# A change to a kernel

A Trainium2 kernel in raw Bass. Each change is traced through the code before it is run; then its result is given, and at the end why.

## The inputs

From the reference program:

~~~python
D_MODEL = 1024
BATCH = 1
SEQ = 1024
DEPTH = 1
N_MIXERS = 2
N_HGRN_LAYERS = (DEPTH + N_MIXERS - 1) // N_MIXERS
N_ATTN_LAYERS = (DEPTH - 1 + N_MIXERS - 1) // N_MIXERS
HGRN_HEAD_DIM = 128
HGRN_HEADS = D_MODEL // HGRN_HEAD_DIM
HGRN_CHUNK = 64
ATTN_HEADS = 16
ATTN_HEAD_DIM = D_MODEL // ATTN_HEADS
DILATED_GROUPS = ((128, 1), (512, 4), (2048, 16))
N_GROUPS = len(DILATED_GROUPS)
ATTN_BLOCK = 128
MLP_HIDDEN = 4 * D_MODEL
NORM_EPS = 1e-6
GRID_W = 64
CTX_LEN = 256
N_FOURIER_GROUPS = 4
FOURIER_GROUP_DIM = 128
FOURIER_WIDTH = N_FOURIER_GROUPS * FOURIER_GROUP_DIM
NA_HEADS = 8
HEAD_DIM = 64
NA_WIDTH = NA_HEADS * HEAD_DIM
IN_WIDTH = FOURIER_WIDTH + 3 * NA_WIDTH
WIN_ROWS = 8
WIN_COLS = 16
N_BRANCHES = 2
D_FF = 4 * D_MODEL
ROPE_THETA = 10000.0
N_MOD = 6
_drawn_inputs = setup_inputs
def setup_inputs(seed=0):
    out = dict(first_inputs(seed))
    for name, value in second_inputs(seed + 1).items():
        if name != "x":
            out[name + "_2"] = value
    return out
def setup_inputs(seed=0):
    import zlib
    import numpy as np
    out = dict(_drawn_inputs(seed))
    spreads = {}
    factors = {'norm_mix': 3.234,
     'norm_mlp': 3.302,
     'norm_final': 3.012,
     'hgrn_out_norm': 4.915,
     'norm1_g_2': 8.0,
     'norm2_g_2': 10.05,
     'q_norm_g_2': 8.0,
     'k_norm_g_2': 8.0,
     'rpb_2': 8.0}
    for name, (base, spread) in spreads.items():
        noise = np.random.default_rng([zlib.crc32(name.encode()), seed]).standard_normal(out[name].shape)
        drawn = base * np.exp(spread * noise) if base else spread * noise
        out[name] = __import__('jax').numpy.asarray(drawn.astype(out[name].dtype))
    for name, factor in factors.items():
        out[name] = (out[name] * factor).astype(out[name].dtype)
    return out
~~~

## The kernel

This version passes the check below. Parts that the changes do not touch are left out, as marked.

~~~python
from contextlib import ExitStack
import numpy as np
import concourse.bass as bass
from concourse import mybir
F = mybir.dt.float32
R = mybir.dt.float32r
U8 = mybir.dt.uint8
ALU = mybir.AluOpType
ACT = mybir.ActivationFunctionType
AX = mybir.AxisListType.X
P = 128
T = 1024
# ... lines 13 to 15 left out
V_MIX, V_MLP, V_FINAL, V_LB, V_ON, V_N1, V_N2, V_C, V_CC, V_BADA = range(0, 80, 8)
V_END = V_BADA + 48
class Queues:
# ... lines 19 to 24 left out
    def mark(self, name):
        self.marks.append((name, len(self.q["tensor"])))
    def sem(self, name):
        if name not in self.sems:
            self.sems[name] = self.ctx.enter_context(self.nc.semaphore("s_" + name))
            self.n[name] = 0
        return self.sems[name]
    def op(self, engine, fn, *waits, sig=True):
        if sig:
            self.sem(engine)
            self.n[engine] += 1
        self.q[engine].append((fn, waits, engine if sig else None, 1))
        return (engine, self.n[engine]) if sig else None
    def dma(self, out, in_, lane, *waits):
        self.sem(lane)
        self.n[lane] += 16
        self.q["sync"].append((lambda e: e.dma_start(out, in_), waits, lane, 16))
        return (lane, self.n[lane])
    def emit(self, engine, e):
        seen = {}
        def wait(w):
            if w is None:
                return
# ... lines 48 to 53 stand in the diff
                seen[name] = value
                e.wait_ge(self.sems[name], value)
        for fn, waits, name, inc in self.q[engine]:
            wait(list(waits))
# ... lines 58 to 60 left out
class Ring:
    def __init__(self, items):
        self.items = items
        self.free = [[] for _ in items]
        self.i = -1
    def get(self):
        self.i = (self.i + 1) % len(self.items)
        return self.items[self.i], self.free[self.i], self.i
    def release(self, i, *tokens):
        self.free[i] = list(tokens)
def run_both(a, b, every=1):
    n = 0
    for _ in a:
# ... lines 74 to 77 left out
        for _ in b:
            pass
def build(nc, xT, vecs, w_in, w_out, m_w1, m_w2, ctxT, w_ada, w_in2, gains, biasE, biasM, w_gate, w_fo, w_ao,
          w_o2, m2_w1, m2_w2, ident_d, masks_d, rope_d, dft_d, cd_d, out, stage=9):
    with ExitStack() as ctx:
        Q = Queues(nc, ctx)
        op, dma = Q.op, Q.dma
        base = 16512
        R1A = base
        HA = R1A + 32768
        WRA = HA + 65536
        WSA = WRA + 8192
        SA = WSA + 32768
        CA = SA + 65536
        def at(name, shape, dt, off):
            return nc.alloc_sbuf_tensor_at(name, shape, dt, offset=off)
# ... lines 94 to 99 left out
        def sa(name, i, dt=F, shape=(P, 1024)):
            return at(name, list(shape), dt, SA + 4096 * i)
        coff = [CA]
        def const(name, shape, dt=F, size=4):
            n = int(np.prod(shape[1:])) * size
            t = at(name, shape, dt, coff[0])
            coff[0] += (n + 31) // 32 * 32
            assert coff[0] <= 229344
            return t
        ident = const("ident", [P, P])
        ones = const("ones", [P, P])
        vec = const("vec", [P, V_END])
# ... lines 112 to 115 left out
        lt = const("lt", [P, 3, 8])
        tot = const("tot", [P, 8])
        csil = const("csil", [P, 8, 2])
# ... lines 119 to 124 stand in the diff
        class Weights:
            def __init__(self):
                self.plan = []
# ... lines 128 to 134 left out
            def pump(self):
                while self.loaded < len(self.plan) and self.loaded < self.taken + 4 and self.released[self.loaded % 4]:
                    n = self.loaded
                    src, a = self.plan[n]
# ... lines 139 to 148 left out
            def get(self, a):
                n = self.taken
                self.taken += 1
                self.pump()
                assert self.loaded > n and self.plan[n][1] == a
                s = n % 4
                v = lambda t: t[:].rearrange("p (a b) -> p a b", a=a)
                return v(Whi[s]), v(Wlo[s]), self.tok[n][0], self.tok[n][1], s
            def release(self, s, tok):
                self.free[s] = [tok]
                self.released[s] = True
                self.pump()
        W = Weights()
        def cols128(w, c0, rows=1024, r0=0):
# ... lines 163 to 203 left out
        def mm(out_, l, r, *waits, start=False, stop=False, sig=False):
            return op("tensor", lambda e: e.matmul(out_, l, r, start=start, stop=stop), *waits, sig=sig)
        def fm_steps(ps, psw, w, kt, Ah, Al, tokh, tokl, m0=0, nw=128):
# ... lines 207 to 225 left out
        def fm_tile(ring, kt, Ah, Al, tokh, tokl, post, w=None, m0=0, release=True):
# ... lines 227 to 233 left out
        def tm_pair(ring, tiles, Ah, Al, tokh, tokl, post):
            ws = [W.get(4), W.get(4)]
            last = None
            for s in range((tiles + 3) // 4):
                ps, psw, i = ring.get()
                nt = min(4, tiles - 4 * s)
                for t in range(nt):
                    o = ps[:, 256 * t:256 * t + 256]
                    c = slice(128 * (4 * s + t), 128 * (4 * s + t) + 128)
                    for k in range(8):
                        wh, wl, th, tl, _ = ws[k // 4]
# ... lines 245 to 247 left out
                        last = mm(o, Al[:, k, c], wh[:, k % 4, :], tokl[k], stop=end, sig=end and t == nt - 1)
                        if k % 2:
                            yield None
# ... lines 251 to 261 stand in the diff
        t_ones = op("vector", lambda e: e.memset(ones[:], 1.0))
        t_eps = op("vector", lambda e: e.memset(eps[:], EPS))
        lbr = vec[:, V_LB:V_LB + 8]
# ... lines 265 to 272 left out
        t_csil = op("vector", lambda e: e.tensor_tensor(csil[:], csil[:], cc, ALU.mult), a)
        class Stats:
            def __init__(self, acc, sq, waits, n=T):
                self.acc, self.sq = acc, sq
                self.sqfree = [list(waits) for _ in sq]
                self.i, self.n = 0, n
                self.tok = list(waits)
            def add(self, x, tok):
                n = self.n
                if self.i == 0:
                    self.tok = [op("scalar", lambda e: e.activation(self.acc[:, :n], x, ACT.Square), tok, self.tok)]
                else:
                    s = self.i % len(self.sq)
                    sq = self.sq[s]
                    a = op("scalar", lambda e: e.activation(sq[:, :n], x, ACT.Square), tok, self.sqfree[s])
                    b = op("vector", lambda e: e.tensor_tensor(self.acc[:, :n], self.acc[:, :n], sq[:, :n], ALU.add),
                           a, self.tok)
                    self.tok = [b]
                    self.sqfree[s] = [b]
                self.i += 1
            def finish(self, ring, rstd, waits, inv=1.0 / 1024):
                ps, psw, i = ring.get()
                n = self.n
                w = min(512, n)
                toks = []
                for c0 in range(0, n, w):
                    c = slice(c0, c0 + w)
                    a = mm(ps[:, c], ones[:], self.acc[:, c], psw, self.tok, t_ones, start=True, stop=True, sig=True)
                    b = op("scalar", lambda e, c=c: e.activation(rstd[:, c], ps[:, c], ACT.Ln, bias=eps[:, 0:1],
                                                                 scale=inv), a, t_eps, waits)
                    d = op("scalar", lambda e, c=c: e.activation(rstd[:, c], rstd[:, c], ACT.Exp, scale=-0.5), b)
                    toks.append(d)
                ring.release(i, toks[-1])
                return toks[-1]
        def split(src, hi, lo, tok, waits, lo_engine="vector"):
            th = op("scalar", lambda e: e.activation(hi, src, ACT.Copy), tok, waits)
            tl = op(lo_engine, lambda e: e.tensor_tensor(lo, src, hi.bitcast(F), ALU.subtract), th, waits)
            return th, tl
        def apply_norm(xk, tok, gain, rstd, rt, tmps, Hh_, Hl_, waits, shift=None, n=T):
            tokh, tokl = [], []
            free = [[] for _ in tmps]
            for k in range(8):
                s = k % len(tmps)
                t = tmps[s]
                a = op("vector", lambda e, k=k, t=t: e.scalar_tensor_tensor(
                    t[:, :n], xk(k), gain(k), rstd[:, :n], ALU.mult, ALU.mult), tok[k], rt, free[s], waits)
                hi, lo = Hh_[:, k, :n], Hl_[:, k, :n]
                if shift is None:
                    th, tl = split(t[:, :n], hi, lo, a, waits, "gpsimd" if k % 2 else "vector")
                else:
                    th = op("scalar", lambda e, k=k, t=t, hi=hi: e.activation(hi, t[:, :n], ACT.Identity,
                                                                              bias=shift(k)), a, waits)
                    tl = op("vector", lambda e, k=k, t=t, hi=hi, lo=lo: e.scalar_tensor_tensor(
                        lo, t[:, :n], shift(k), hi.bitcast(F), ALU.add, ALU.subtract), th, waits)
                free[s] = [th, tl]
                tokh.append(th)
                tokl.append(tl)
            return tokh, tokl, free
# ... lines 331 to 346 left out
        tokh, tokl, fr = apply_norm(lambda k: R1[:, k, :], t_x, col(V_MIX), t2, rt, [t3, kST, St], Hh, Hl, [t_vec])
# ... lines 348 to 350 left out
        B = Ring(psum[2:4])
        A.free = [list(allps.free[0]), list(allps.free[1])]
        B.free = [list(allps.free[2]), list(allps.free[3])]
        c3 = lambda t: t[:].rearrange("p (c m) -> p c m", m=128)
        mring = Ring(Mt)
        free = {n: [] for n in ("q", "P", "Sf", "k", "sg", "acc", "kST", "St", "tot", "V")}
# ... lines 357 to 377 left out
                last_t["P"] = op("vector", lambda e: e.tensor_scalar(Pt[:], Pt[:], oml[:, h:h + 1], lb[:, h:h + 1],
                                                                     ALU.mult, ALU.add), a, t_lb)
# ... lines 380 to 399 left out
        def scan_levels(h):
# ... lines 401 to 442 left out
            tks = op("gpsimd", lambda e: e.tensor_tensor(kS[:], kt_[:], Sf[:], ALU.mult), kw, tk, ts)
# ... lines 444 to 518 left out
        for h in range(8):
            Q.mark("head")
            run_both(head_f(h), tail, 1)
            drain(head_q(h))
# ... lines 523 to 527 left out
        drain(tail)
        h_read = last_t["proj"]
        Q.mark("wout")
        tokh, tokl = [], []
# ... lines 532 to 536 left out
        allps.free = [A.free[0], A.free[1], B.free[0], B.free[1]]
# ... lines 538 to 549 left out
        tx = list(t_x)
        st = Stats(t1, [kST, t3], [free["t1"], free["kST"], free["t3"], free["t2"]])
        for m in range(8):
            drain(fm_tile(allps, 8, Hh, Hl, tokh, tokl, add_tile(m, st, tok=tx)))
        h_read = allps_last = Q.n["tensor"]
        h_read = ("tensor", h_read)
        def mlp(tx, tokh, tokl, waits, st_of, scale=None, done=None):
# ... lines 557 to 566 stand in the diff
                sl = t % 5
                def post(ps, last, ring, i):
# ... lines 569 to 580 stand in the diff
                    w = W.get(4)
                    for mm_ in range(2):
                        m = 2 * j + mm_
                        ps, psw, i = allps.get()
                        for part in range(2):
                            for k in range(4):
                                sl = (4 * c + k) % 5
                                th, tl = at_[4 * c + k]
                                for hf in range(2):
                                    cs = slice(512 * hf, 512 * hf + 512)
# ... lines 591 to 594 left out
                                    else:
                                        last = mm(ps[:, cs], w[0][:, k, ws], al[:, sl, cs], tl, stop=(k == 3),
                                                  sig=(k == 3 and hf == 1))
                        if mm_ == 1:
                            W.release(w[4], last)
                        if m == 7:
# ... lines 601 to 608 stand in the diff
            for t in range(4):
                s1(t)
            for c in range(8):
                if c < 7:
                    s1(4 * c + 4)
                s2(c)
# ... lines 615 to 630 stand in the diff
            st = done["st"]
            rs = sa("rs", 12)
            rt = st.finish(allps, rs, done["relu"])
            st2 = Stats(n1, [n2, n3], [rt, done["relu"]])
            for k in range(8):
                tx[k] = op("vector", lambda e, k=k: e.scalar_tensor_tensor(
                    R1[:, k, :], R1[:, k, :], vec[:, V_FINAL + k:V_FINAL + k + 1], rs[:], ALU.mult, ALU.mult),
                    rt, tx[k])
                if stage > 3:
# ... lines 640 to 662 stand in the diff
            gA = lambda j: (lambda k: modA[:, j, k:k + 1])
            mc = lambda m0, w0=0: (lambda k: mods[:, m0 + k, w0:w0 + 1])
            Q.mark("n2norm")
            rt = st2.finish(allps, rs, tx[7])
            t_sp = [dma(xs_d[k], R1[:, k, :], f"sp{k}", tx[k]) for k in range(8)]
            tokh, tokl, fr = apply_norm(lambda k: R1[:, k, :], tx, gA(0), rs, rt, [n1, n2, n3], Hh, Hl,
                                        [h_read, t_A, st2.sqfree, st2.tok], shift=mc(0))
# ... lines 670 to 679 stand in the diff
            for a in range(2):
                cdt += split(cdr[:, a, :], CD[a][0], CD[a][1], d, n_done)
            tU = []
            ufree = {"f1": n_done, "f2": n_done, "f3": n_done}
            sp_done = [t_sp, x_free]
            def u_post(c0):
                held = {}
                def post(s, ps, last, ring, i):
# ... lines 688 to 690 left out
                    ps0, l0, _, i0 = held[0]
# ... lines 692 to 698 left out
                    for par, (f, t, nm) in enumerate(((f2, b, "f2"), (f3, c, "f3"))):
                        f4 = f[:].rearrange("p (t c) -> p t c", c=256)
                        th, tl = split(f4, U[par][0][:, :, c0:c0 + 256], U[par][1][:, :, c0:c0 + 256], t, sp_done)
                        ufree[nm] = [th, tl]
                        tU.extend([th, tl])
                return post
# ... lines 705 to 715 stand in the diff
                    for g in range(4):
                        o = ps[:, 256 * g:256 * g + 256]
                        gs = slice(128 * g, 128 * g + 128)
                        for k in range(4):
                            mm(o, U[par][0][:, k, gs], w[0][:, k, :], psw, w[2], tU, start=(k == 0))
                            mm(o, U[par][0][:, k, gs], w[1][:, k, :], w[3])
# ... lines 722 to 742 stand in the diff
                tY.extend([th, tl])
# ... lines 744 to 750 stand in the diff
            ctmp = [at(f"ctmp{i}", [P, 256], F, R1A + 12288 + 1024 * i) for i in range(3)]
            hch, hcl = at("hch", [P, 8, 256], R, SA + 8 * 4096), at("hcl", [P, 8, 256], R, SA + 10 * 4096)
# ... lines 753 to 765 stand in the diff
                r.free = [[u_done, tU, cdt] for _ in r.free]
            Q.mark("gate1")
            mf_st = {}
# ... lines 769 to 775 left out
            for m in range(0, 8, 2):
                sigs = []
                for x in range(2):
                    drain(fm_tile(allps, 8, Hh, Hl, tokh, tokl, gate(sigs)))
                w = W.get(4)
                for x in range(2):
                    def post(ps, last, ring, i, x=x):
                        g, a, gi = sigs[x]
                        o, ow, oi = mfr.get()
                        b = op("vector", lambda e: e.tensor_tensor(o[:], g[:], ps[:], ALU.mult), a, last, ow)
                        ring.release(i, b)
                        sgr.release(gi, b)
# ... lines 788 to 813 stand in the diff
                n = nt * 256
                def post(s, ps, last, ring, i):
                    v3 = lambda t: t[:, 0:n].rearrange("p (x c) -> p x c", c=64)
                    b3 = [P, n // 64, 64]
                    ss = small[:, 0:n // 64]
# ... lines 819 to 829 left out
                    src = a1
                    if roped:
# ... lines 832 to 841 left out
                                    t_rope, fre["a3"])
                        c = op("vector", lambda e: e.tensor_tensor(a2[:, 0:n], a2[:, 0:n], a3_[:, 0:n], ALU.add),
                               g, d)
# ... lines 845 to 867 stand in the diff
            for j in range(2):
                drain(tm_pair(allps, 2, hch, hcl, tch, tcl, heads_post(2, 1, kcT, 2 * j, False, ctx_done)))
            for j in range(2):
# ... lines 871 to 876 left out
                drain(tm_pair(allps, 2, hch, hcl, tch, tcl, vpost))
            hc_read = pe_now()
            ctx_att = list(att)
            bias_free = [[y_read], [y_read]]
            bias_t = {}
            def load_bias(h):
                i = h % 2
# ... lines 884 to 890 stand in the diff
                att = []
                drain(tm_pair(allps, 8, Hh, Hl, tokh, tokl, heads_post(4, 0, qT, 0, True, attf["qT"])))
                drain(tm_pair(allps, 8, Hh, Hl, tokh, tokl, heads_post(4, 1, kT, 0, True, attf["qT"])))
                def vpost(s, ps, last, ring, i):
# ... lines 895 to 897 left out
                    ring.release(i, a)
                    att.append(a)
                if half == 0:
# ... lines 901 to 909 stand in the diff
                OR = Ring([psum[3][:, 0:512], psum[3][:, 512:1024]])
                OR.free = [list(allps.free[3]) for _ in range(2)]
                its = [(hh, j) for hh in range(4) for j in (0, 1, 6, 7, 2, 3, 4, 5)]
                state = {}
# ... lines 914 to 928 stand in the diff
                        bias = bm[b][:].rearrange("p a b -> p (a b)")
                    else:
                        i0 = rs_ - 2 * j + 6
                        bias = be[b][:, i0:i0 + 8, :].rearrange("p a b -> p (a b)")
                    pt, pw, pi = pr.get()
# ... lines 934 to 948 stand in the diff
                                                             accum_out=col_(3)), a)
                    state[n] = dict(pt=pt, pi=pi, x=[x1, x2], L=L, rs=rs_, z=z)
                def tr(n):
                    s = state[n]
# ... lines 953 to 970 stand in the diff
                    pr.release(s["pi"], last)
                    o, ow, oi = ptr.get()
                    c1 = op("vector", lambda e: e.tensor_copy(o[:, 0:512], ps[:, 0:512]), first, ow)
# ... lines 974 to 976 left out
                    ptstate["free"] = [c1, c2]
                    s["o"], s["oi"], s["c"] = o, oi, [c1, c2]
                def pv(n):
# ... lines 980 to 1023 stand in the diff
                for n in range(N + 2):
                    if n < N:
                        qk(n)
# ... lines 1027 to 1031 left out
                allps.free = [SR.free[0], SR.free[1], ptstate["free"], [OR.free]]
            a_read = pe_now()
            t_mf = [dma(R1[:, m, :], mf_d[m], f"x{m}", a_read, mf_done, att_t) for m in range(8)]
            Q.mark("gate2")
# ... lines 1036 to 1046 stand in the diff
            tm_ = [None] * 8
            for m in range(0, 8, 2):
                sigs = []
                for x in range(2):
# ... lines 1051 to 1055 left out
                    drain(fm_tile(allps, 8, Hh, Hl, tokh, tokl, gpost))
                w = W.get(4)
                for x in range(2):
                    def post(ps, last, ring, i, mx=m + x, x=x):
                        g, a, gi = sigs[x]
                        o, ow, oi = mr2.get()
# ... lines 1062 to 1068 left out
                    drain(fm_tile(allps, 4, yah, yal, tyh, tyl, post, w=w, m0=128 * x, release=(x == 1)))
# ... lines 1070 to 1081 left out
            for m in range(8):
                drain(fm_tile(allps, 8, Hh, Hl, tokh, tokl, add_tile(m, st, mc(16), tok=tx)))
# ... lines 1084 to 1141 left out
    for par in range(2):
# ... lines 1143 to 1157 left out
def kernel(**inputs):
# ... lines 1159 to 1162 left out
    args = [nc.dram_tensor("in_" + n, a.shape, mybir.dt.from_np(a.dtype), kind="ExternalInput").ap()
            for n, a in arrays.items()]
    args.append(nc.dram_tensor("out_0", (8, 128, 1024), F, kind="ExternalOutput").ap())
# ... lines 1166 to 1169 left out
~~~

## The check

Each version is built for the chip and then run in the instruction-level simulator with its race detector on. The run must end, and the outputs must be finite and agree with the reference within bounds. A version can fail by a data race, a semaphore race, a deadlock, NaN or inf, wrong values, a read of memory that it has not written, or a refusal by the build. The simulator fills memory that was never written with NaN and refuses most reads of bytes that still belong to an earlier tile.

## Change 1, to the kernel above

~~~diff
--- before.py
+++ after.py
@@ -48,6 +48,9 @@
             if isinstance(w, list):
                 for x in w:
                     wait(x)
+                return
+            if isinstance(w, dict):
+                wait(list(w.values()))
                 return
             name, value = w
             if seen.get(name, 0) < value:
@@ -119,6 +122,9 @@
         mods = const("mods", [P, 48, 2])
         modA = const("modA", [P, 3, 8])
         small = const("small", [P, 96])
+        gq = const("gq", [P, 128])
+        spare = coff[0]
+        assert spare + 3328 <= 229344
         psum = [ctx.enter_context(nc.psum_tensor(f"ps{i}", [P, 1024], F)) for i in range(4)]
         xs_d = nc.dram_tensor("xs_scratch", [8, P, T], F, kind="Internal").ap()
         mf_d = nc.dram_tensor("mf_scratch", [8, P, T], F, kind="Internal").ap()
@@ -251,11 +257,16 @@
                 if s == (tiles + 3) // 4 - 1:
                     for w in ws:
                         W.release(w[4], last)
+                flush()
                 post(s, ps, last, ring, i)
         def drain(g):
             for _ in g:
                 pass
         allps = Ring(psum)
+        pending = []
+        def flush():
+            while pending:
+                pending.pop(0)()
         t_id = dma(ident[:], ident_d, "c0")
         t_vec = dma(vec[:], vecs, "c1")
         t_x = [dma(R1[:, k, :], xT[k], f"x{k}") for k in range(8)]
@@ -557,10 +568,11 @@
             ah = at("ah" + ("2" if scale else ""), [P, 5, T], R, SA)
             al = at("al" + ("2" if scale else ""), [P, 5, T], R, SA + 5 * 4096)
             nm = "m2" if scale else "m1"
-            tr = Ring([sa(nm + "r0", 10), sa(nm + "r1", 11)])
-            sr = Ring([sa(nm + "s0", 12), sa(nm + "s1", 13)])
-            for r in (tr, sr):
-                r.free = [list(waits) for _ in r.free]
+            tr = Ring([sa(nm + f"r{i}", 10 + i) for i in range(3)])
+            tr.free = [list(waits) for _ in tr.free]
+            def hook():
+                if done.get("hook"):
+                    next(done["hook"], None)
             afree = [list(waits) for _ in range(5)]
             at_ = {}
             def s1(t):
@@ -569,12 +581,11 @@
                     rl, w1, i1 = tr.get()
                     a = op("scalar", lambda e: e.activation(rl[:], ps[:], ACT.Relu), last, w1)
                     ring.release(i, a)
-                    sq, w2, i2 = sr.get()
-                    b = op("vector", lambda e: e.tensor_tensor(sq[:], rl[:], rl[:], ALU.mult), a, w2)
-                    tr.release(i1, b)
-                    th, tl = split(sq[:], ah[:, sl, :], al[:, sl, :], b, afree[sl])
-                    sr.release(i2, th, tl)
+                    b = op("vector", lambda e: e.tensor_tensor(rl[:], rl[:], rl[:], ALU.mult), a)
+                    th, tl = split(rl[:], ah[:, sl, :], al[:, sl, :], b, afree[sl])
+                    tr.release(i1, th, tl)
                     at_[t] = (th, tl)
+                    hook()
                 drain(fm_tile(allps, 8, Hh, Hl, tokh, tokl, post))
             def s2(c):
                 for j in range(4):
@@ -601,8 +612,12 @@
                             for k in range(4):
                                 afree[(4 * c + k) % 5] = [last]
                         if c == 7 and m == 0:
+                            if done.get("hook"):
+                                drain(done["hook"])
                             done["st"] = st_of()
                         add_tile(m, done.get("st"), scale, tx, final=(c == 7))(ps, last, allps, i)
+                        if c < 7:
+                            hook()
                         if c == 7 and done.get("post"):
                             done["post"](m)
             Q.mark("mlp")
@@ -615,16 +630,50 @@
                 if c < 7:
                     for t in range(4 * c + 5, 4 * c + 8):
                         s1(t)
-            done["relu"] = [x for r in (tr, sr) for f in r.free for x in f]
+            done["relu"] = [tr.free]
         if stage >= 2:
             Q.mark("norm2")
             rt = st.finish(allps, t2, st.sqfree[0])
             tokh, tokl, fr = apply_norm(lambda k: R1[:, k, :], tx, col(V_MLP), t2, rt, [t3, sa("t4", 9), sa("t5", 8)],
                                         Hh, Hl, [h_read, st.sqfree[1], st.sqfree[0]])
-            tn = [tokl[-1], tokl[-2], tokh[-1]]
+            tn = [tokl[-1], tokl[-2], tokl[-3], tokh[-1], tokh[-2]]
             done = {}
             n1, n2, n3 = sa("n1", 14), sa("n2", 15), sa("n3", 13)
-            mlp(tx, tokh, tokl, tn, lambda: Stats(n1, [n2], tn), done=done)
+            mod_t = []
+            def modulations():
+                raws = Ring([n3, n1])
+                raws.free = [[tn, h_read]] * 2
+                afree = [tn, h_read]
+                b3 = vec[:, V_BADA:V_BADA + 48]
+                for part in range(8):
+                    w, c0 = (0, part) if part < 6 else (1, part - 6)
+                    t = afree
+                    for k in range(8):
+                        raw, rw, ri = raws.get()
+                        d = dma(raw[:], w_ada[128 * k:128 * k + 128, 1024 * c0:1024 * c0 + 1024], f"a{ri}", rw)
+                        s_ = csil[:, k, w:w + 1]
+                        if k == 0:
+                            t = op("vector", lambda e, raw=raw, s_=s_: e.tensor_scalar(n2[:], raw[:], s_, None,
+                                                                                      ALU.mult), d, t, t_csil)
+                        else:
+                            t = op("vector", lambda e, raw=raw, s_=s_: e.scalar_tensor_tensor(
+                                n2[:], raw[:], s_, n2[:], ALU.mult, ALU.add), d, t)
+                        raws.release(ri, t)
+                        yield None
+                    yield None
+                    ps, psw, i = allps.get()
+                    for j in range(8):
+                        last = mm(ps[:, j:j + 1], n2[:, 128 * j:128 * j + 128], ones[:, 0:1], psw, t, start=True,
+                                  stop=True, sig=(j == 7))
+                    afree = [last]
+                    m = op("vector", lambda e, ps=ps, c0=c0, w=w: e.tensor_tensor(
+                        mods[:, 8 * c0:8 * c0 + 8, w], ps[:, 0:8], b3[:, 8 * c0:8 * c0 + 8], ALU.add), last)
+                    allps.release(i, m)
+                    mod_t.append(m)
+                done["ada"] = [afree, raws.free]
+                yield None
+            done["hook"] = modulations()
+            mlp(tx, tokh, tokl, tn, lambda: Stats(n1, [n2], [tn, done["ada"]]), done=done)
             h_read = ("tensor", Q.n["tensor"])
         if stage >= 3:
             Q.mark("final")
@@ -640,23 +689,9 @@
                     st2.add(R1[:, k, :], tx[k])
         if stage > 3:
             pe_now = lambda: ("tensor", Q.n["tensor"])
-            araw = [sa(f"araw{i}", i) for i in range(10)]
-            af = [[h_read] for _ in araw]
-            Q.mark("ada")
-            ps, psw, pi = allps.get()
-            for m in range(48):
-                r = m % 10
-                d = dma(araw[r][:].rearrange("p (k c) -> p k c", k=8),
-                        w_ada[:, 128 * m:128 * m + 128].rearrange("(k p) c -> p k c", p=P), f"a{r}", af[r])
-                for k in range(8):
-                    a = mm(ps[:, 2 * m:2 * m + 2], araw[r][:, 128 * k:128 * k + 128], csil[:, k, :], psw, d, t_csil,
-                           start=(k == 0), stop=(k == 7), sig=(k == 7))
-                af[r] = [a]
-            t_mod = op("vector", lambda e, ps=ps: e.tensor_tensor(
-                mods[:], ps[:, 0:96].rearrange("p (m c) -> p m c", c=2),
-                vec[:, V_BADA:V_BADA + 48][:, :, None].broadcast_to([P, 48, 2]), ALU.add), a)
-            allps.release(pi, t_mod)
-            ada_done = a
+            t_mod = mod_t
+            ada_done = mod_t
+            af = []
             for j, (g0, m0, w0) in enumerate(((V_N1, 8, 0), (V_N1, 8, 1), (V_N2, 32, 0))):
                 t_A = op("vector", lambda e, j=j, g0=g0, m0=m0, w0=w0: e.scalar_tensor_tensor(
                     modA[:, j, :], mods[:, m0:m0 + 8, w0], 1.0, vec[:, g0:g0 + 8], ALU.add, ALU.mult), t_mod)
@@ -670,10 +705,11 @@
             x_free = [tokh, tokl]
             U = [[at(f"U{a}{b}", [P, 4, 512], R, R1A + 8192 * (2 * a + b)) for b in range(2)] for a in range(2)]
             Yh, Yl = at("Yh", [P, 4, T], R, SA), at("Yl", [P, 4, T], R, SA + 16384)
-            Z = [[sa(f"Z{a}{b}", 8 + 2 * a + b, R) for b in range(2)] for a in range(2)]
+            Z = [[[sa(f"Z{z}{a}{b}", (8, 12)[z] + 2 * a + b, R) for b in range(2)] for a in range(2)]
+                 for z in range(2)]
             f1, f2, f3 = sa("f1", 12), sa("f2", 13), sa("f3", 14)
-            CD = [[sa(f"CD{b}", 15, R, (P, 4, 128))[:, 2 * b + a, :] for b in range(2)] for a in range(2)]
-            cdr = at("cdr", [P, 2, 128], F, SA + 15 * 4096 + 2048)
+            CD = [[at(f"CD{a}{b}", [P, 128], R, spare + 512 * (2 * a + b))[:] for b in range(2)] for a in range(2)]
+            cdr = at("cdr", [P, 2, 128], F, SA + 8 * 4096)
             n_done = [tokl[-1], tokl[-2], tokl[-3], tokh[-1]]
             d = dma(cdr[:], cd_d, "c3", n_done, ada_done)
             cdt = []
@@ -705,11 +741,14 @@
             Q.mark("U")
             for c0 in (0, 256):
                 drain(tm_pair(allps, 8, Hh, Hl, tokh, tokl, u_post(c0)))
-            zfree = [[], []]
+            zs = Ring([0, 1])
             tY = []
-            y_wait = [ada_done, af]
+            y_wait = [ada_done, af, cdt]
+            zs.free[1] = [ufree]
+            zs.free[0] = [n_done]
             def dft_step(par, j):
                 tz = []
+                zi, zw, _ = zs.get()
                 for cs in range(2):
                     w = W.get(4)
                     ps, psw, i = allps.get()
@@ -722,21 +761,22 @@
                             last = mm(o, U[par][1][:, k, gs], w[0][:, k, :], stop=(k == 3),
                                       sig=(k == 3 and g == 3))
                     W.release(w[4], last)
-                    th, tl = split(ps[:], Z[cs][0][:], Z[cs][1][:], last, [zfree[cs], y_wait])
+                    th, tl = split(ps[:], Z[zi][cs][0][:], Z[zi][cs][1][:], last, [zw, y_wait])
                     allps.release(i, th, tl)
                     tz.append((th, tl))
-                return tz
-            def chan_step(par, j, tz):
+                return zi, tz
+            def chan_step(par, j, ztz):
+                zi, tz = ztz
+                Zz = Z[zi]
                 ps, psw, i = allps.get()
                 for g in range(4):
                     o = ps[:, 256 * g:256 * g + 256]
                     gs = slice(256 * g, 256 * g + 256)
                     for cs in range(2):
-                        mm(o, CD[cs][0], Z[cs][0][:, gs], psw, tz[cs][0], cdt, start=(cs == 0))
-                        mm(o, CD[cs][1], Z[cs][0][:, gs])
-                        last = mm(o, CD[cs][0], Z[cs][1][:, gs], tz[cs][1], stop=(cs == 1), sig=(cs == 1 and g == 3))
-                zfree[0] = [last]
-                zfree[1] = [last]
+                        mm(o, CD[cs][0], Zz[cs][0][:, gs], psw, tz[cs][0], cdt, start=(cs == 0))
+                        mm(o, CD[cs][1], Zz[cs][0][:, gs])
+                        last = mm(o, CD[cs][0], Zz[cs][1][:, gs], tz[cs][1], stop=(cs == 1), sig=(cs == 1 and g == 3))
+                zs.release(zi, last)
                 v = lambda t: t[:].rearrange("p g (n two) -> p g n two", two=2)[:, :, 256 * j:256 * j + 256, par]
                 th, tl = split(ps[:].rearrange("p (g n) -> p g n", g=4), v(Yh), v(Yl), last, [y_wait])
                 allps.release(i, th, tl)
@@ -744,7 +784,10 @@
             Q.mark("dft")
             for par in range(2):
                 for j in range(2):
-                    chan_step(par, j, dft_step(par, j))
+                    tz = dft_step(par, j)
+                    flush()
+                    pending.append(lambda par=par, j=j, tz=tz: chan_step(par, j, tz))
+            flush()
             u_done = pe_now()
             cx = at("cx", [P, 8, 256], F, R1A)
             cacc, csq, crs = (at(n, [P, 256], F, R1A + 8192 + 1024 * i) for i, n in enumerate(("cacc", "csq", "crs")))
@@ -753,13 +796,9 @@
             gnq = at("gnq", [P, 128], F, R1A + 24576 - 512)
             tcx = dma(cx[:], ctxT.rearrange("k p t -> p k t"), "c3", u_done, tU)
             t_g = dma(gnq[:], gains, "c4", u_done, tU)
-            Q.mark("ctxnorm")
             stc = Stats(cacc, [csq], [u_done, tU], n=256)
             for k in range(8):
                 stc.add(cx[:, k, :], tcx)
-            rtc = stc.finish(allps, crs, [u_done, tU])
-            tch, tcl, _ = apply_norm(lambda k: cx[:, k, :], [tcx] * 8, gA(1), crs, rtc, ctmp, hch, hcl,
-                                     [u_done, tU], shift=mc(0, 1), n=256)
             mfr = Ring([sa("mf0", 12), sa("mf1", 13)])
             sgr = Ring([sa("sgr0", 14), sa("sgr1", 15)])
             for r in (mfr, sgr):
@@ -788,26 +827,32 @@
                         mf_st[m + x] = dma(mf_d[m + x], o[:], f"mf{(m + x) % 2}", b)
                         mfr.release(oi, mf_st[m + x])
                     drain(fm_tile(allps, 4, Yh, Yl, [tY] * 4, [tY] * 4, post, w=w, m0=128 * x, release=(x == 1)))
+                if m == 0:
+                    rtc = stc.finish(allps, crs, [u_done, tU])
+                    tch, tcl, _ = apply_norm(lambda k: cx[:, k, :], [tcx] * 8, gA(1), crs, rtc, ctmp, hch, hcl,
+                                             [u_done, tU], shift=mc(0, 1), n=256)
             y_read = pe_now()
             mf_done = [mf_st[6], mf_st[7]]
-            qT = at("qT", [P, 2, T], F, R1A)
-            kT = at("kT", [P, 2, T], F, R1A + 8192)
+            qT = at("qT", [P, 4, T], F, R1A)
+            kT = at("kT", [P, 2, T], F, SA + 12 * 4096)
             Vx = at("Vx", [P, 8, 256], F, R1A + 16384)
             kcT = at("kcT", [P, 4, 256], F, R1A + 24576)
             vc = at("vc", [P, 2, 512], F, R1A + 28672)
-            gq = const("gq", [P, 128])
             rope = at("rope", [P, 2, 8, 64], F, SA)
             a1, a2, a3_ = (sa(n, 1 + i) for i, n in enumerate(("a1", "a2", "a3")))
             ya = at("ya", [P, 4, T], F, SA + 8 * 4096)
-            be = [at(f"be{i}", [P, 14, 64], F, SA + (4 + i) * 4096) for i in range(2)]
-            bm = [at(f"bm{i}", [P, 9, 64], F, SA + (6 + i) * 4096) for i in range(2)]
-            pr = Ring([sa("pr0", 12), sa("pr1", 13)])
-            ptr = Ring([sa("pt0", 14), sa("pt1", 15)])
-            for r, src in ((pr, mfr), (ptr, sgr)):
-                r.free = [list(f) for f in src.free]
+            aA = SA + 4 * 4096
+            be = [at(f"be{i}", [P, 14, 64], F, aA + 3584 * i) for i in range(2)]
+            bm = [at(f"bm{i}", [P, 9, 64], F, aA + 7168 + 2304 * i) for i in range(2)]
+            pr = Ring([at("pr0", [P, 832], F, spare), at("pr1", [P, 832], F, aA + 11776)])
+            ptr = Ring([at(f"pt{i}", [P, 896], F, SA + 14 * 4096 + 3584 * i) for i in range(2)])
+            pr.free = [[u_done, y_read]] * 2
+            ptr.free = [[u_done, y_read, mfr.free, sgr.free]] * 2
             ctx_done = [tch, tcl, rtc, stc.tok, stc.sqfree]
             t_gq = op("vector", lambda e: e.tensor_scalar(gq[:, 0:64], gnq[:, 0:64], 0.125, None, ALU.mult), t_g)
             t_gk = op("vector", lambda e: e.tensor_copy(gq[:, 64:128], gnq[:, 64:128]), t_g)
+            t_qz = [op("gpsimd", lambda e: e.memset(qT[64:128, 0:4:2, :], 0.0), ctx_done, u_done),
+                    op("gpsimd", lambda e: e.memset(qT[0:64, 1:4:2, :], 0.0), ctx_done, u_done)]
             t_rope = dma(rope[:], rope_d.rearrange("p two t c -> p two t c"), "c5", y_read)
             fre = {n: [y_read] for n in ("a1", "a2", "a3")}
             def heads_post(nt, which, dst, tile0, roped, dfree):
@@ -845,23 +890,32 @@
                         fre["a1"] = [g, d]
                         fre["a3"] = [c]
                         src = a2
-                    ps2, pw, i2 = ring.get()
-                    for cb in range(2):
-                        for t in range(nt):
-                            l2 = op("tensor", lambda e, cb=cb, t=t: e.transpose(
-                                ps2[:, 128 * (cb * nt + t):128 * (cb * nt + t) + 128],
-                                src[:, 256 * t + 128 * cb:256 * t + 128 * cb + 128], ident[:]), pw, c,
-                                sig=(cb == 1 and t == nt - 1))
-                    if roped:
-                        fre["a2"] = [l2]
-                    else:
-                        fre["a1"] = [l2]
-                        fre["a2"] = [c]
-                    td = op("scalar", lambda e: e.activation(
-                        dst[:, tile0:tile0 + 2, 512 * s:512 * s + 128 * nt],
-                        ps2[:, 0:256 * nt].rearrange("p (cb t) -> p cb t", cb=2), ACT.Copy), l2, dfree)
-                    ring.release(i2, td)
-                    att.append(td)
+                    def later():
+                        ps2, pw, i2 = ring.get()
+                        for cb in range(2):
+                            for t in range(nt):
+                                l2 = op("tensor", lambda e, cb=cb, t=t: e.transpose(
+                                    ps2[:, 128 * (cb * nt + t):128 * (cb * nt + t) + 128],
+                                    src[:, 256 * t + 128 * cb:256 * t + 128 * cb + 128], ident[:]), pw, c,
+                                    sig=(cb == 1 and t == nt - 1))
+                        if roped:
+                            fre["a2"] = [l2]
+                        else:
+                            fre["a1"] = [l2]
+                            fre["a2"] = [c]
+                        tc = slice(512 * s, 512 * s + 128 * nt)
+                        p3 = ps2[:, 0:256 * nt].rearrange("p (cb t) -> p cb t", cb=2)
+                        if which == 0:
+                            td = [op("scalar", lambda e: e.activation(dst[0:64, 0:4:2, tc], p3[0:64], ACT.Copy), l2,
+                                     dfree),
+                                  op("vector", lambda e: e.tensor_copy(dst[64:128, 1:4:2, tc], p3[64:128]), l2,
+                                     dfree)]
+                        else:
+                            td = [op("scalar", lambda e: e.activation(dst[:, tile0:tile0 + 2, tc], p3, ACT.Copy), l2,
+                                     dfree)]
+                        ring.release(i2, *td)
+                        att.extend(td)
+                    pending.append(later)
                 return post
             att = []
             Q.mark("ctxproj")
@@ -884,7 +938,7 @@
                 bias_t[h] = [dma(be[i][:], biasE[h], f"be{i}", bias_free[i]),
                              dma(bm[i][:], biasM[h], f"bm{i}", bias_free[i])]
             tya = []
-            attf = {"qT": [ctx_done, t_gq, t_gk], "O": [y_read]}
+            attf = {"qT": [ctx_done, t_gq, t_gk, u_done, y_read, mfr.free, sgr.free], "O": []}
             Q.mark("dummy")
             for half in range(2):
                 Q.mark("qkv")
@@ -901,9 +955,8 @@
                     load_bias(0)
                     load_bias(1)
                 drain(tm_pair(allps, 8, Hh, Hl, tokh, tokl, vpost))
-                att_t = [list(att), ctx_att]
-                Ob = [sa(f"Ob{half}0", 1), sa(f"Ob{half}1", 2)]
-                of = [[fre["a1"], fre["a2"], fre["a3"], attf["O"]] for _ in Ob]
+                flush()
+                att_t = [list(att), ctx_att, t_qz]
                 SR = Ring(psum[0:2])
                 SR.free = [list(allps.free[0]), list(allps.free[1])]
                 ptfree = list(allps.free[2])
@@ -914,15 +967,15 @@
                 def qk(n):
                     hh, j = its[n]
                     h = 4 * half + hh
-                    cb, pb = hh // 2, 64 * (hh % 2)
+                    cb = hh // 2
                     mid_ = 2 <= j <= 5
                     rs_ = 2 * j - 4 if mid_ else (0 if j < 2 else 8)
                     ps, psw, i = SR.get()
-                    q = qT[pb:pb + 64, cb, 128 * j:128 * j + 128]
-                    mm(ps[:, 0:512], q, kT[pb:pb + 64, cb, 64 * rs_:64 * rs_ + 512], psw, att_t, start=True, stop=True)
-                    if mid_:
-                        mm(ps[:, 512:576], q, kT[pb:pb + 64, cb, 64 * rs_ + 512:64 * rs_ + 576], start=True, stop=True)
-                    last = mm(ps[:, 576:832], q, kcT[pb:pb + 64, 2 * half + cb, :], start=True, stop=True, sig=True)
+                    q = qT[:, hh, 128 * j:128 * j + 128]
+                    k0, na = 64 * rs_, 320 if mid_ else 256
+                    mm(ps[:, 512 - na:512], q, kT[:, cb, k0:k0 + na], psw, att_t, start=True, stop=True)
+                    mm(ps[:, 512:768], q, kT[:, cb, k0 + na:k0 + na + 256], start=True, stop=True)
+                    last = mm(ps[:, 768:1024], q, kcT[:, 2 * half + cb, :], start=True, stop=True, sig=True)
                     L = 576 if mid_ else 512
                     b = h % 2
                     if mid_:
@@ -934,15 +987,15 @@
                     z = 32 + 8 * (n % 4)
                     col_ = lambda c: small[:, z + c:z + c + 1]
                     o4 = state.get(("s", n - 4))
-                    a = op("vector", lambda e: e.tensor_reduce(col_(0), ps[:, 576:832], AX, ALU.max), last, o4)
-                    a = op("vector", lambda e: e.tensor_tensor_reduce(pt[:, 0:L], ps[:, 0:L], bias, 1.0, col_(0),
+                    a = op("vector", lambda e: e.tensor_reduce(col_(0), ps[:, 768:1024], AX, ALU.max), last, o4)
+                    a = op("vector", lambda e: e.tensor_tensor_reduce(pt[:, 0:L], ps[:, 768 - L:768], bias, 1.0, col_(0),
                                                                       ALU.add, ALU.max, col_(1)), a, pw, bias_t[h])
                     if j == 5:
                         bias_free[b] = [a]
                         if h + 2 < 8:
                             load_bias(h + 2)
                     a = op("vector", lambda e: e.tensor_scalar(col_(2), col_(1), -1.0, None, ALU.mult), a)
-                    x2 = op("scalar", lambda e: e.activation(pt[:, 576:832], ps[:, 576:832], ACT.Exp, bias=col_(2),
+                    x2 = op("scalar", lambda e: e.activation(pt[:, L:L + 256], ps[:, 768:1024], ACT.Exp, bias=col_(2),
                                                              accum_out=col_(4)), a, pw)
                     SR.release(i, x2)
                     x1 = op("scalar", lambda e: e.activation(pt[:, 0:L], pt[:, 0:L], ACT.Exp, bias=col_(2),
@@ -953,18 +1006,21 @@
                     hh, j = its[n]
                     ps = psum[2]
                     col_ = lambda c: small[:, s["z"] + c:s["z"] + c + 1]
+                    pt, L = s["pt"], s["L"]
+                    half9 = L == 576
                     a = op("vector", lambda e: e.tensor_tensor(col_(5), col_(3), col_(4), ALU.add), s["x"])
-                    s["r"] = op("vector", lambda e: e.reciprocal(col_(6), col_(5)), a)
-                    pt = s["pt"]
-                    half9 = s["L"] == 576
+                    a = op("vector", lambda e: e.reciprocal(col_(6), col_(5)), a)
+                    a = op("vector", lambda e: e.tensor_scalar(pt[:, 0:L + 256], pt[:, 0:L + 256], col_(6), None,
+                                                               ALU.mult), a)
+                    state[("s", n)] = a
                     for b in range(4):
                         last = op("tensor", lambda e, b=b: e.transpose(ps[:, 128 * b:128 * b + 128],
                                                                        pt[:, 128 * b:128 * b + 128], ident[:]),
-                                  ptstate["free"], s["x"], sig=(b == 3))
+                                  ptstate["free"], a, sig=(b == 3))
                     first = last
                     for b in range(2):
                         last = op("tensor", lambda e, b=b: e.transpose(ps[:, 512 + 128 * b:640 + 128 * b],
-                                                                       pt[:, 576 + 128 * b:704 + 128 * b], ident[:]),
+                                                                       pt[:, L + 128 * b:L + 128 * b + 128], ident[:]),
                                   sig=(b == 1 and not half9))
                     if half9:
                         last = op("tensor", lambda e: e.transpose(ps[0:64, 768:896], pt[:, 512:576], ident[:]))
@@ -980,44 +1036,25 @@
                     s = state.pop(n)
                     hh, j = its[n]
                     h = 4 * half + hh
-                    ob_, ow_, oi_ = OR.get()
-                    O = ob_[:, 0:64]
+                    pb = 64 * (hh % 2)
+                    ob, ow, oi = OR.get()
+                    O = ob[pb:pb + 64, 0:128]
                     t0 = s["rs"] // 2
                     o = s["o"]
                     half9 = s["L"] == 576
                     for b in range(4):
-                        mm(O, o[:, 128 * b:128 * b + 128], Vx[:, t0 + b, 64 * hh:64 * hh + 64], ow_, s["c"],
+                        mm(O, Vx[:, t0 + b, 64 * hh:64 * hh + 64], o[:, 128 * b:128 * b + 128], ow, s["c"],
                            start=(b == 0))
                     for b in range(2):
-                        last = mm(O, o[:, 512 + 128 * b:640 + 128 * b], vc[:, b, 64 * h:64 * h + 64],
+                        last = mm(O, vc[:, b, 64 * h:64 * h + 64], o[:, 512 + 128 * b:640 + 128 * b],
                                   stop=(b == 1 and not half9), sig=(b == 1 and not half9))
                     if half9:
-                        last = mm(O, o[0:64, 768:896], Vx[0:64, t0 + 4, 64 * hh:64 * hh + 64], stop=True, sig=True)
+                        last = mm(O, Vx[0:64, t0 + 4, 64 * hh:64 * hh + 64], o[0:64, 768:896], stop=True, sig=True)
                     ptr.release(s["oi"], last)
-                    ob = Ob[hh // 2]
-                    c0 = 128 * j + 64 * (hh % 2)
-                    rc = small[:, s["z"] + 6:s["z"] + 7]
-                    t = op("vector", lambda e: e.tensor_scalar(ob[:, c0:c0 + 64], O, rc, None, ALU.mult), last,
-                           s["r"], of[hh // 2] if hh % 2 == 0 else None)
-                    state[("s", n)] = t
-                    OR.release(oi_, t)
-                    if hh % 2 == 1 and j in (7, 5):
-                        tiles = (0, 1, 6, 7) if j == 7 else (2, 3, 4, 5)
-                        yb, yw, yi = OR.get()
-                        for x, jj in enumerate(tiles):
-                            l2 = op("tensor", lambda e, x=x, jj=jj: e.transpose(
-                                yb[:, 128 * x:128 * x + 128], ob[:, 128 * jj:128 * jj + 128], ident[:]),
-                                t, yw, sig=(x == 3))
-                        cbk = 2 * half + hh // 2
-                        if j == 7:
-                            dst = ya[:, cbk, :].rearrange("p (a b) -> p a b", b=256)[:, 0:4:3, :]
-                            srcv = yb.rearrange("p (a b) -> p a b", b=256)
-                        else:
-                            dst, srcv = ya[:, cbk, 256:768], yb
-                        ty = op("scalar", lambda e: e.activation(dst, srcv, ACT.Copy), l2, hc_read)
-                        OR.release(yi, ty)
-                        attf["O"] = [l2]
-                        tya.append(ty)
+                    ty = op("scalar", lambda e: e.activation(ya[pb:pb + 64, 2 * half + hh // 2, 128 * j:128 * j + 128],
+                                                             O, ACT.Copy), last, hc_read)
+                    OR.release(oi, ty)
+                    tya.append(ty)
                 ptstate = {"free": ptfree}
                 Q.mark("attn")
                 N = len(its)
@@ -1036,11 +1073,11 @@
             yah, yal = at("yah", [P, 4, T], R, SA), at("yal", [P, 4, T], R, SA + 16384)
             sgr2 = Ring([sa("sg20", 12), sa("sg21", 13)])
             mr2 = Ring([sa("mr20", 14), sa("mr21", 15)])
-            for r, src in ((sgr2, pr), (mr2, ptr)):
-                r.free = [list(f) for f in src.free]
+            for r in (sgr2, mr2):
+                r.free = [[a_read, ptr.free]] * 2
             tyh, tyl = [], []
             for k in range(4):
-                th, tl = split(ya[:, k, :], yah[:, k, :], yal[:, k, :], tya, [a_read, bias_free, fre["ss"]])
+                th, tl = split(ya[:, k, :], yah[:, k, :], yal[:, k, :], tya, [a_read, bias_free, fre["ss"], pr.free])
                 tyh.append(th)
                 tyl.append(tl)
             sgr = sgr2
~~~

### Trace

1. Hunks in order.
- `wait` accepts dicts.
- `gq` moves up; `spare` asserts 3328 bytes.
- `tm_pair` calls `flush()` before `post`; `pending` is a list of deferred thunks.
- MLP: `tr` has three slots (10, 11, 12), `sr` is gone, squaring is in place, `hook()` is called.
- `modulations()` uses n3/n1 (slots 13/14) for raws, n2 (15) as accumulator, lanes a0/a1, and PSUM columns 0:8. The old "ada" block is removed.
- `Z` is doubled (slots 8-11, 12-15), `CD` moves to `spare`, `cdr` to slot 8.
- `chan_step` is deferred one step; the context norm moves behind m == 0 of gate1.
- `qT` has four zero-padded head planes, `kT` sits in slots 12-13; bias, `pr` and `ptr` are repacked.
- `heads_post` defers its transposes; QK columns are shifted; P is normalised before transposing; PV gives its output already transposed; `Ob` is removed; gate2 waits change.

2. Space. SA = 155776 and CA = 221312, so constants have 8032 bytes. The printed ones are ident 512, ones 512, vec 480, lt 96, tot 32, csil 64, mods 384, modA 96, small 384, gq 512: 3072 in all. With 3328 for `spare`, 1632 bytes remain for left-out lines 112-115. That total cannot be formed, so a small build risk stays. `be` ends at aA+7168, `bm` at aA+11776, `pr1` at aA+15104, under 16384. `pt1` ends 7168 bytes into slots 14-15.

3. Can the hook reach its PSUM while the ring would wrap onto a held slot? The generator yields 9 times per part, 72 in all, and once more after `done["ada"]`. Calls before `s2(7)` number 32 from `s1` and 7*8 = 56 from `s2`, 88 together. The drain at c == 7, m == 0 therefore finds it exhausted. Hooks in `s1` run after `ring.release(i, a)`. In `s2` they follow the `add_tile` post, whose body is left out but which is handed ring and index.

4. Modulation data. Part 0, k = 0: DMA into n3 waits `[tn, h_read]`, and the vector op writes n2 waiting d, tn, `t_csil`. k = 1 uses n1 on a1; k = 2 returns to n3 after `raws.release(0, t)`. A lane's next DMA follows a vector op that waited for the previous full increment. Part 1 rewrites n2 only after `afree = [last]`. The generator starts inside `mlp`, so `h_read` is the earlier PE token. Is `tn` enough for slots 13-15? The norm temporaries rotate over three; `tokl[-3]` on gpsimd follows its own `th`, so k = 5, 6, 7 are covered.

5. Modulation values. Rows `128*k + p` match csil[:, k]. The matmul of `n2[:, 128*j:...]` against `ones[:, 0:1]` sums over partitions, and column 8*c0+j is the old m. For w = 1 only c0 = 0, 1 are made; the readers are modA j = 1 (mods 8:16) and `mc(0, 1)` (0:8). Each column is a closed group; the Trainium skill's PSUM page says a first matmul clears written bits, not data, so eight groups in one bank keep their results.

6. MLP ring. `rl` goes Relu, in-place square, then `split`; its release holds th and tl. Slot 12 then becomes `rs`, whose write waits `done["relu"] = [tr.free]`. That list is live, but nothing releases into it after this MLP. st waits `done["ada"]`; st2's n3 write waits `rt`, issued behind st's first scalar op, which waited for ada. Closed.

7. Live lists could make a wait name a later token. `ufree` is changed only in U and first used as a wait on Z in dft. `mfr.free` and the old `sgr.free` are final after gate1, since `sgr = sgr2` rebinds a name. `ptr.free` and `pr.free` in gate2 are final. Every wait names an op queued earlier, so no cycle arises.

8. Z rotation: dft0 takes 0; dft1 takes 1, then chan0 releases 0; dft2 takes 0, then chan1 releases 1; dft3 takes 1; chan2, and a last flush runs chan3. `cdr` in slot 8 is read by `cdt`, which `y_wait` holds before Z[0]. Z[1] covers f1-f3 through `[ufree]`; slot 15 (n2) was read before H existed, and the Z write waits a PE token after the U matmuls. Y writes over ah/al wait later PE tokens, although `ada_done` is now a vector token.

9. The context norm writes slots 8-11 after `u_done`, when the last `chan_step` has read Z. Its temporaries lie in old U space. qT's memsets wait `ctx_done` and `u_done`, covering cx, crs and ctmp; cacc's PE read is covered by `rtc`.

10. Deferred `later`: could `fre["a2"]` be stale or `att` be the wrong list? `flush()` precedes the next `post`, so `fre` is updated before a1/a2 are rewritten. The last context thunk runs in the first V pair, before `ctx_att = list(att)`. kT's last thunk runs in that half's V pair, before `att_t`. Its `src`, `c` and `s` belong to one `post` call. Closed.

11. `later` reads ps2 by scalar on partitions 0:64 and vector on 64:128, unordered. By the Trainium skill's PSUM page, different quadrants of one bank may be accessed together, and both are only readers. `ring.release(i2, *td)` holds both. Partitions 0:64 fill planes 0 and 2, 64:128 planes 1 and 3; the memsets fill the complements, so `qT[:, hh, ...]` has no unwritten byte, and the full 128-row product against `kT[:, cb]` adds only zeros.

12. kT overlays mf0/mf1; `attf["qT"]` now contains `mfr.free`, the DMA reads, plus `y_read`. ptr waits both rings' frees. pr0 overlays CD behind `u_done`; pr1 overlays Yl behind `y_read`. Half 1's reassignment of `attf["qT"]`, if any, is in left-out lines.

13. QK: for j = 2, k0 = 0 and na = 320: columns 192:512, then 512:768 with keys 320:576, context 768:1024; no matmul crosses a bank. j = 5 has k0 = 384, ending at 960. j = 0 uses 256:512 and 512:768. The reduction reads `768 - L:768`; pt is contiguous to L+256, at most 832. `tr` scales all of it after x1 and x2, and the transposes wait `a`. Small columns are reused four iterations later behind `state[("s", n)] = a`, which is after the last read of `col_(6)`.

14. PV: Vx [keys, 64] stationary and o [keys, 128 queries] moving give [64, 128] at partitions 0 or 64, a legal column position. The tail uses K = 64 from partition 0 on both operands. Each OR item is its own bank, released by `ty`. `ya[pb:pb+64, 2*half + hh//2, 128*j:...]` is filled for all heads and j. It overlays hch/hcl and waits `hc_read`.

15. Gate2: slots 12-15 wait `a_read` and `ptr.free`; `yal` over biases and pr1 waits `bias_free` and `pr.free`. R1 reloads wait `a_read`, after the qT reads. With `Ob` gone, a1/a2 have no other user.

16. No fault stands. The riskiest new access is kT written over the mf buffers, closed by `attf["qT"]` carrying `mfr.free`; next is the split PSUM read, closed by separate quadrants. Residual doubt lies in the unseen constants and left-out attention lines. The forecast is a pass.

Verdict before the run: it passes the check (chance of passing: 80 in 100).

### Result

The version read memory that it had not written, or went out of bounds.

~~~text
RuntimeError: Attempt to read data for sbuf tensor ya_147 (id: 104) accessed memory that's potentially conflicting with
  - hch_131 (line 96, 
~~~

## Trying a fix

The message says that a read of `ya_147` (id 104) met bytes still owned by `hch_131`; line 96 belongs to `hch`, and the text is cut there. `hch` fills slots 8-9, which are `ya` blocks 0 and 1. `op` only queues a lambda, and `emit` runs it after `build` has left `for half in range(2)`. The change wrote `2 * half + hh // 2` inside the scalar lambda, so `half` is 1 for every queued copy: blocks 2 and 3 are written twice, 0 and 1 never. Gate2's `split(ya[:, k, :], ...)` then reads `hch` bytes at k = 0. The removed code computed `cbk` at queue time. The repair must do so for the destination, in `pv`. Other printed new lambdas use call locals, defaults or fixed names; `mm` evaluates its operands at once.

~~~diff
--- before.py
+++ after.py
@@ -1052,6 +1052,6 @@
                         last = mm(O, Vx[0:64, t0 + 4, 64 * hh:64 * hh + 64], o[0:64, 768:896], stop=True, sig=True)
                     ptr.release(s["oi"], last)
-                    ty = op("scalar", lambda e: e.activation(ya[pb:pb + 64, 2 * half + hh // 2, 128 * j:128 * j + 128],
-                                                             O, ACT.Copy), last, hc_read)
+                    dst = ya[pb:pb + 64, 2 * half + hh // 2, 128 * j:128 * j + 128]
+                    ty = op("scalar", lambda e: e.activation(dst, O, ACT.Copy), last, hc_read)
                     OR.release(oi, ty)
                     tya.append(ty)
~~~

`dst` is formed while `half` holds its queued value and is local to each `pv` call, so halves 0 and 1 write blocks 0-1 and 2-3, with both partition halves and all eight `j`. No space, count or wait changes; `hc_read` already orders the writes after the last `hch` and `hcl` reads. The failed read likely came first in gate2, so attention had run. Later gate2 code and the final values, not yet checked, are the remaining risk. Chance of passing: 88 in 100.

The patched version passed the check.

The pass confirms that the destination slice formed in `pv` was the one fault the check met, and that gate2 and the final values hold behind it; the patched version was not run on a chip. The patch cures the fault, adds no wait and gives up no part of the change. No other printed place needs mending. The run does not show that the failed read was gate2's first; that stays likely.

## Why change 1 failed

Python looks up a name inside a lambda when the lambda is called, and `emit` calls it after the loop has ended. Before the change, `cbk` and `dst` were computed in `pv`, outside the lambda, which protected these lines.

A chip would be harmed (not run): the code makes gate2 use context-norm data as the attention output of the first half's heads.

The trace in hindsight. Step 14 went wrong. It set down `ya[pb:pb+64, 2*half + hh//2, 128*j:...]` and closed with "is filled for all heads and j", evaluating the slice as if at the `op` call. When the lambda runs was never asked.

The printed code showed it: `self.q[engine].append((fn, waits, engine if sig else None, 1))` stores the function, and many lambdas bind loop values by default arguments such as `k=k`, `c=c`, `par=par`.

Step 10 checked what one `post` call captures for `later`, but the same question was not put to the lambda in `pv`. Step 14's remark that `ya` waits `hc_read` is true and settles order only, not which planes are written. Step 16 then found no fault and ranked kT over the mf buffers as the riskiest access. The patched version passes with that access unchanged. The constant and bias sizes, the 88 hook calls and the 832 columns recount correctly.

To carry over. When a change moves an index expression into a lambda that a queue calls later, ask of each name in it whether it is bound again after the lambda is made, by an enclosing loop or by a later assignment, a local of the same call included. Unless a default argument fixes it, evaluate such a name at the value it has when the queue calls the lambda before deciding which bytes are read or written.
